# A change to a kernel

A Trainium2 kernel in Tile for eight cores. Each change is traced through the code before it is run; then its result is given, and at the end why.

## The inputs

From the reference program:

~~~python
D_MODEL = 1024
BATCH = 1
SEQ = 256
DEPTH = 2
HGRN_HEADS = 8
HGRN_EXPAND = 128
HGRN_VDIM = 128
HGRN_KEY_WIDTH = HGRN_HEADS * HGRN_EXPAND
HGRN_VAL_WIDTH = HGRN_HEADS * HGRN_VDIM
HGRN_SCALE = HGRN_EXPAND ** -0.5
CHUNK = 64
F_MIN = 1e-6
CONV_CH = D_MODEL
CONV_K = 3
D_FF = 2816
N_EXPERTS = 8
TOP_K = 2
EPS = 1e-6
N_DENSE = (DEPTH + 1) // 2
N_MOE = DEPTH // 2
IN_SPLITS = (HGRN_KEY_WIDTH, HGRN_KEY_WIDTH, HGRN_VAL_WIDTH, HGRN_VAL_WIDTH,
             CONV_CH, CONV_CH, CONV_CH, D_MODEL, D_MODEL)
IN_WIDTH = sum(IN_SPLITS)
kernel_name = "hgrn2_shortconv_gated_merge_moe"
_drawn_inputs = setup_float32
def setup_float32(seed: int = 0) -> dict:
    key = jax.random.key(0)
    ks = jax.random.split(key, 20)
    nrm = lambda k, shape, fan_in: jax.random.normal(k, shape, jnp.float32) * (fan_in ** -0.5)
    gain = lambda k, shape: 1.0 + 0.05 * jax.random.normal(k, shape, jnp.float32)
    return {
        "x": jax.random.normal(ks[0], (BATCH, SEQ, D_MODEL), jnp.float32),
        "w_in": nrm(ks[1], (DEPTH, D_MODEL, IN_WIDTH), D_MODEL),
        "lower_bounds": 0.1 * jax.random.normal(ks[2], (DEPTH, HGRN_KEY_WIDTH), jnp.float32),
        "hgrn_norm_w": gain(ks[3], (DEPTH, HGRN_VDIM)),
        "conv_w": nrm(ks[4], (DEPTH, CONV_K, CONV_CH), CONV_K),
        "w_proj_hgrn": nrm(ks[5], (DEPTH, HGRN_VAL_WIDTH, D_MODEL), HGRN_VAL_WIDTH),
        "w_proj_conv": nrm(ks[6], (DEPTH, CONV_CH, D_MODEL), CONV_CH),
        "w_out": nrm(ks[7], (DEPTH, D_MODEL, D_MODEL), D_MODEL),
        "norm_mix": gain(ks[8], (DEPTH, D_MODEL)),
        "norm_ffn": gain(ks[9], (DEPTH, D_MODEL)),
        "dense_w1": nrm(ks[10], (N_DENSE, D_MODEL, D_FF), D_MODEL),
        "dense_w3": nrm(ks[11], (N_DENSE, D_MODEL, D_FF), D_MODEL),
        "dense_w2": nrm(ks[12], (N_DENSE, D_FF, D_MODEL), D_FF),
        "router_w": nrm(ks[13], (N_MOE, D_MODEL, N_EXPERTS), D_MODEL),
        "expert_w1": nrm(ks[14], (N_MOE, N_EXPERTS, D_MODEL, D_FF), D_MODEL),
        "expert_w3": nrm(ks[15], (N_MOE, N_EXPERTS, D_MODEL, D_FF), D_MODEL),
        "expert_w2": nrm(ks[16], (N_MOE, N_EXPERTS, D_FF, D_MODEL), D_FF),
        "final_norm": gain(ks[17], (D_MODEL,)),
    }
def setup_float32(seed=0):
    import zlib
    import numpy as np
    out = dict(_drawn_inputs(seed))
    spreads = {}
    factors = {'lower_bounds': 4.987}
    for name, (base, spread) in spreads.items():
        noise = np.random.default_rng([zlib.crc32(name.encode()), seed]).standard_normal(out[name].shape)
        drawn = base * np.exp(spread * noise) if base else spread * noise
        out[name] = __import__('jax').numpy.asarray(drawn.astype(out[name].dtype))
    for name, factor in factors.items():
        out[name] = (out[name] * factor).astype(out[name].dtype)
    return out
def setup_inputs():
    return {k: jnp.asarray(v).astype(jnp.bfloat16) for k, v in setup_float32(0).items()}
~~~

## The kernel

This version passes the check below. Parts that the changes do not touch are left out, as marked.

~~~python
import math
import numpy as np
import concourse.bass as bass
from concourse import mybir
BF = mybir.dt.bfloat16
F32 = mybir.dt.float32
H = mybir.dt.float16
AF = mybir.ActivationFunctionType
ALU = mybir.AluOpType
GROUPS = [list(range(8))]
T = 256
EPS = 1e-6
SCALE = 128 ** -0.5
EMAX = 1e17
NRING = 26
NE = 53
OFF = [0, 0, 1, 3, 6, 10, 15, 21]
def input_shard_spec():
    c = ("core_a", "core_b", "hbm")
    return {
        "lower_bounds": (None, c),
        "conv_w": (None, None, c),
# ... lines 23 to 33 left out
def decay_matrix():
    e = np.zeros((128, 128 + 2 * NE), np.float32)
    def pre(c, n):
        v = np.zeros(128, np.float32)
        v[64 * c:64 * c + n] = 1
        return v
    for t in range(128):
        c, b, s = t // 64, (t % 64) // 8, t % 8
        e[:, t] = pre(c, 8 * b + s + 1) - pre(c, 8 * b + 4)
    for c in range(2):
        o = 128 + c * NE
        for i in range(1, 8):
            for j in range(i):
                e[:, o + OFF[i] + j] = pre(c, 8 * i) - pre(c, 8 * j + 4)
        for b in range(8):
            e[:, o + 28 + b] = pre(c, 8 * b + 4) - pre(c, 8 * b)
            e[:, o + 36 + b] = pre(c, 8 * b + 4)
            e[:, o + 44 + b] = pre(c, 64) - pre(c, 8 * b + 4)
        e[:, o + 52] = pre(c, 64)
    return e
def kernel(tc, ins, outs):
    nc = tc.nc
    out = outs[0][0]
    s_ = np.arange(64)
    dm = ((s_[:, None] // 8 == s_[None, :] // 8) & (s_[:, None] <= s_[None, :])).astype(np.float32)
    z_ = np.zeros((64, 64), np.float32)
    dm = np.tile(np.block([[dm, z_], [z_, dm]]), (1, 2))
    ident = np.eye(128, dtype=np.float32)
    tri = np.triu(np.ones((128, 128), np.float32), 1)
    iota = np.broadcast_to(np.arange(256, dtype=np.float32)[None, :], (128, 256))
    NC_ = 128 + 128 + 2 * NE + 256 + 128 + 256
    O_E, O_DM, O_TRI, O_IO = 128, 362, 618, 746
    consts = np.concatenate([ident, decay_matrix(), dm, tri, iota], axis=1).astype(np.float16)
    cdram = nc.inline_tensor(np.ascontiguousarray(consts))
    ctx = [
        tc.sbuf_pool(name="const", bufs=1),
        tc.sbuf_pool(name="wts", bufs=1),
        tc.sbuf_pool(name="act", bufs=1),
        tc.psum_pool(name="psum", bufs=8),
    ]
    cp, wp, ap, pp = [c.__enter__() for c in ctx]
    def ps(shape, dtype=F32):
        return pp.tile(shape, dtype, name="ps", tag="ps")
    def big(name, dtype=H, shape=(128, 8, 256)):
        return ap.tile(list(shape), dtype, name=name, tag="b4", bufs=3)
    def t1(name, dtype=F32):
        return ap.tile([128, 256], dtype, name=name, tag="t1", bufs=8)
    xt = big("xt", BF, (128, 2, 1024))
    xsrc = ins["x"][0].rearrange("(k p) c -> p k c", p=128)
    cst = cp.tile([64, 128], BF, name="cst")
    nc.vector.memset(cst[:], 0.0)
    cc_ = cp.tile([128, NC_], H, name="cc_")
    for tb in range(2):
        nc.scalar.dma_start(out=xt[:, tb], in_=xsrc[:, tb])
    nc.scalar.dma_start(out=cc_[:], in_=cdram[:])
    nc.scalar.preload_act_table_set("natural_log_exp_and_others")
    nc.sync.dma_start(out=cst[0:16, :], in_=ins["norm_mix"].rearrange("l (k p) -> (l k) p", p=128))
    nc.sync.dma_start(out=cst[40:42, :], in_=ins["hgrn_norm_w"][:, :])
    nc.sync.dma_start(out=cst[42:48, :], in_=ins["conv_w"].rearrange("l j c -> (l j) c"))
    pid = nc.sync.partition_id()
    xo_t = ap.tile([128, 2, 128], BF, name="xo_t")
    cst2 = cp.tile([4, 128], BF, name="cst2")
    def own_loads():
        nc.sync.dma_start(out=cst2[0:2, :], in_=ins["norm_ffn"][:, bass.ds(pid * 128, 128)])
        nc.sync.dma_start(out=cst2[2:4, :], in_=ins["norm_mix"][:, bass.ds(pid * 128, 128)])
        nc.sync.dma_start(out=xo_t[:], in_=xsrc[:, :, bass.ds(pid * 128, 128)])
    wt = {}
    queue = []
    def wtile():
        return wp.tile([128, 2048], BF, name="w", tag="w", bufs=NRING)
    def q_mixer(l):
        wv = ins["w_in"][l].rearrange("(k p) (g c) -> p k g c", p=128, g=9)
        srcs = {g: wv[:, :, g, bass.ds(pid * 128, 128)] for g in range(9)}
        for n in ("w_proj_conv", "w_proj_hgrn", "w_out"):
            srcs[n] = ins[n][l].rearrange("(k p) c -> p k c", p=128)
        for a, b in ((1, 0), (2, 3), (6, 4), (5, 8), (7, "w_proj_conv"), ("w_proj_hgrn", "w_out")):
            def go(a=a, b=b, t=[]):
                t.append(wtile())
                wt[l, a] = t[0][:, 0:1024].rearrange("p (k c) -> p k c", k=8)
                return nc.sync.dma_start(out=wt[l, a], in_=srcs[a])
            def go2(b=b, t=go.__defaults__[2]):
                wt[l, b] = t[0][:, 1024:2048].rearrange("p (k c) -> p k c", k=8)
                return nc.sync.dma_start(out=wt[l, b], in_=srcs[b])
            queue.extend([go, go2])
    def q_dense():
        for nm in ("dense_w1", "dense_w3"):
            src = ins[nm][0].rearrange("(k p) c -> p k c", p=128)
            for k0, n in ((0, 4), (4, 4)):
                def go(nm=nm, src=src, k0=k0, n=n):
                    t = wtile()
                    v = t[:, 0:n * 352].rearrange("p (k c) -> p k c", k=n)
                    for k in range(n):
                        wt[nm, k0 + k] = v[:, k, :]
                    return nc.sync.dma_start(out=v, in_=src[:, k0:k0 + n])
                queue.append(go)
        def go_a():
            t = wtile()
            v = t[:].rearrange("p (k c) -> p k c", k=2)
            wt["dense_w2", 0], wt["dense_w2", 1] = v[:, 0], v[:, 1]
            return nc.sync.dma_start(out=v, in_=ins["dense_w2"][0, 0:256].rearrange("(k p) c -> p k c", p=128))
        def go_b():
            t = wtile()
            wt["dense_w2", 2] = t[:, 0:1024]
            return nc.sync.dma_start(out=t[0:96, 0:1024], in_=ins["dense_w2"][0, 256:352])
# ... lines 138 to 141 left out
                def go(j=j, n=n):
                    t = wtile()
                    v = t[:].rearrange("p (k c) -> p k c", k=8)
                    wt[n, j] = v
                    return nc.sync.dma_start(out=v, in_=ins[n][0, 0].rearrange("(k p) c -> p k c", p=128)[:, :, j * 256:(j + 1) * 256])
                queue.append(go)
            def go2(j=j):
                t = wtile()
                v = t[:].rearrange("p (k c) -> p k c", k=2)
                wt["expert_w2", j] = v
                return nc.sync.dma_start(out=v, in_=ins["expert_w2"][0, 0, j * 256:(j + 1) * 256, :].rearrange("(k p) c -> p k c", p=128))
# ... lines 153 to 157 left out
    def behind(i, *gates, kind=None):
        for g in gates:
            tc.add_manual_dep(i.ins, g.ins.name,
                              mybir.DependencyInfo(kind or mybir.DependencyClass.Sync, mybir.DependencyReason.DATA),
                              reason="order")
        return i
    NOSYNC = mybir.DependencyClass.NoSync
    def exp_table(gate):
        behind(nc.scalar.preload_act_table_set("natural_log_exp_and_others"), gate, kind=NOSYNC)
    def silu_table(gate):
        behind(nc.scalar.preload_act_table_set("silu_and_others"), gate, kind=NOSYNC)
    def keep_warm(n, prev):
        t = ps([128, 512])
        for _ in range(n):
            behind(nc.tensor.matmul(t[:], lhsT=onesb[:], rhs=warm[:], start=True, stop=True), prev, kind=NOSYNC)
    def release(n, gate=None):
        for _ in range(min(n, len(queue))):
            d = queue.pop(0)()
            if gate is not None:
                behind(d, gate)
                gate = None
    release(4)
    own_loads()
    rw = cp.tile([128, 8], BF, name="rw")
    nc.sync.dma_start(out=rw[:], in_=ins["router_w"][0])
    ohh = cp.tile([128, 8], H, name="ohh")
    nc.sync.dma_start(out=ohh[:], in_=cdram[bass.ds(pid, 1), 0:8].to_broadcast([128, 8]))
    fwb = cp.tile([128, 128], BF, name="fwb")
    nc.sync.dma_start(out=fwb[:], in_=ins["final_norm"][bass.ds(pid * 128, 128)].unsqueeze(0).to_broadcast([128, 128]))
    lbb = cp.tile([128, 2, 128], BF, name="lbb")
    nc.sync.dma_start(out=lbb[:], in_=ins["lower_bounds"][:, :].unsqueeze(0).to_broadcast([128, 2, 128]))
    release(8)
    idh = cc_[:, 0:128]
    trih = cc_[:, O_TRI:O_TRI + 128]
    iot = cc_[:, O_IO:O_IO + 256]
    idb = cp.tile([128, 128], BF, name="idb")
    nc.vector.tensor_copy(idb[:], idh)
    idf = cp.tile([128, 128], F32, name="idf")
    nc.vector.tensor_copy(idf[:], idh)
    Eh = cc_[:, O_E:O_E + 128 + 2 * NE]
    En = cp.tile([128, 128 + 2 * NE], H, name="En")
    nc.gpsimd.tensor_scalar_mul(En[:], Eh, -1.0)
    dmask = cp.tile([128, 256], mybir.dt.uint16, name="dmask")
    nc.gpsimd.tensor_copy(dmask[:], cc_[:, O_DM:O_DM + 256])
    scA = cp.tile([128, 2, 128], H, name="scA")
    nc.gpsimd.memset(scA[:], 0.0)
    scB = cp.tile([128, 2, 128], H, name="scB")
    nc.gpsimd.memset(scB[:], 0.0)
    kST = cp.tile([128, 3, 128], BF, name="kST")
    nc.gpsimd.memset(kST[:], 0.0)
    warm = cp.tile([128, 512], BF, name="warm")
    nc.vector.memset(warm[:], 0.0)
    zrow = warm[0:1, :]
    oneh = cp.tile([128, 8], F32, name="oneh")
    onesh = cp.tile([128, 128], H, name="onesh")
    nc.vector.memset(onesh[:], 1.0)
    onef = cp.tile([128, 128], F32, name="onef")
    nc.vector.memset(onef[:], 1.0)
    onesb = cp.tile([128, 128], BF, name="onesb")
    nc.vector.memset(onesb[:], 1.0)
    epsb = cp.tile([128, 1], F32, name="epsb")
    nc.vector.memset(epsb[:], EPS)
    lnsc = cp.tile([128, 1], F32, name="lnsc")
    nc.vector.memset(lnsc[:], math.log(SCALE))
    kk = cp.tile([128, 4, 8, 64], BF, name="kk")
    nc.gpsimd.memset(kk[:], 0.0)
    vp = cp.tile([128, 258], H, name="vp")
    nc.gpsimd.memset(vp[:, 0:2], 0.0)
    hT0 = big("hT0")
    ssq = ap.tile([128, 2], F32, name="ssq")
    junk = big("junk", BF, (128, 2, 1024))
    for tb in range(2):
# ... lines 230 to 233 left out
        for tb in range(2):
# ... lines 235 to 240 left out
    cw = cp.tile([128, 64], F32, name="cw")
# ... lines 242 to 247 left out
    x_own = ap.tile([128, 256], F32, name="x_own")
    def own_x():
        po = ps([128, 256], BF)
        for tb in range(2):
            nc.tensor.transpose(po[:, tb * 128:(tb + 1) * 128], xo_t[:, tb, :], idb[:])
        nc.vector.tensor_copy(x_own[:], po[:])
        pc2 = ps([128, 4], BF)
        nc.tensor.transpose(pc2[:], cst2[:], idb[0:4, 0:4])
        nc.vector.tensor_copy(cw[:, 50:54], pc2[:])
    def late_constants(gate):
        behind(nc.vector.tensor_copy(oneh[:], ohh[:]), gate)
        rwh = cp.tile([128, 8], H, name="rwh")
        nc.vector.tensor_copy(rwh[:], rw[:])
        lbd = cp.tile([128, 128], F32, name="lbd")
        lb_b = cp.tile([128, 128], F32, name="lb_b")
        omlb_b = cp.tile([128, 128], F32, name="omlb_b")
        behind(nc.vector.tensor_sub(lbd[:], lbb[:, 0], lbb[:, 1]), gate)
        nc.vector.tensor_scalar_min(lbd[:], lbd[:], 80.0)
        nc.scalar.activation(lbd[:], lbd[:], AF.Exp)
        nc.scalar.activation(lbd[:], lbd[:], AF.Ln, bias=1.0)
        nc.scalar.activation(lb_b[:], lbd[:], AF.Exp, scale=-1.0)
        nc.vector.tensor_scalar(omlb_b[:], lb_b[:], -1.0, 1.0, ALU.mult, ALU.add)
        omlb_h = cp.tile([128, 128], H, name="omlb_h")
        nc.vector.tensor_copy(omlb_h[:], omlb_b[:])
        return rwh, lb_b, omlb_b, omlb_h
    cdiag = {}
    def conv_diags(l):
        for j in range(3):
            d = cp.tile([128, 128], H, name=f"cdg{l}{j}")
            nc.gpsimd.tensor_scalar_mul(d[:], idh, cw[:, 42 + 3 * l + j:43 + 3 * l + j])
            cdiag[l, j] = d
    conv_diags(0)
    RW = 148
    class Exchange:
        def __init__(self, *names):
            self.buf = {n: ap.tile([128, 8, RW if n[0] == "x" else 128], F32, name=n, tag="rx_" + n, bufs=1) for n in names}
            self.names = names
            self.cm = tc.collective(replica_groups=GROUPS, shared_outs=[b[:] for b in self.buf.values()], sems=len(names))
            self.c = self.cm.__enter__()
        def send(self, name, src, w, **pattern):
            g = self.buf[name][:, :, 0:w]
            sem = self.c.sems[self.names.index(name)]
            n = self.c.remote_dma_broadcast_einops(g, src, remote_sem=sem, **pattern)
            self.c.wait_inc(sem, n, acquire=[self.buf[name][:]])
            return g
        def ag(self, name, src, w):
            return self.send(name, src, w, repeat="R p f -> S p R f")
        def a2a(self, name, src, w):
            return self.send(name, src, w, rearrange="R p S f -> S p R f")
        def close(self):
            self.cm.__exit__(None, None, None)
    def act_rstd(dst, src, n):
        lnt = ap.tile(list(dst.shape), F32, name="lnt", tag="lnt", bufs=2)
        nc.scalar.activation(lnt[:], src, AF.Ln, bias=epsb[:], scale=1.0 / n)
        return nc.scalar.activation(dst, lnt[:], AF.Exp, scale=-0.5)
    rs_exp = []
    def token_rstd(ss):
        rs = ap.tile([128, 2], F32, name="rs")
        rs_exp.append(act_rstd(rs[:], ss, 1024))
        return rs
    def bc_rstd(rs):
        rh = ap.tile([128, 2], H, name="rh")
        rl = ap.tile([128, 2], F32, name="rl")
        nc.vector.tensor_copy(rh[:], rs[:])
        nc.vector.tensor_sub(rl[:], rs[:], rh[:])
        dg = ap.tile([128, 2, 2, 128], H, name="dg", tag="t1", bufs=8)
        prs = ps([128, 256])
        for tb in range(2):
# ... lines 316 to 321 left out
        def copy():
            rb = ap.tile([128, 256], F32, name="rb")
            nc.scalar.copy(rb[:], prs[:])
            return rb
        return copy
    pe_last = [None]
    def mm8(w, g):
        p = ps([128, 256])
        for k in range(8):
            pe_last[0] = nc.tensor.matmul(p[:], lhsT=w[:, k, :], rhs=g[:, k, 0:256], start=(k == 0), stop=(k == 7))
        return p
    def send_x(ex, name, wcol):
        m = ap.tile([128, 130], F32, name="xmsg")
        nc.vector.tensor_scalar_mul(m[:, 0:128].bitcast(H), x_own[:], cw[:, wcol:wcol + 1])
        xsq = ap.tile([128, 256], BF, name="xsq")
        nc.scalar.activation(xsq[:], x_own[:], AF.Square)
        pss = ps([128, 2])
        for tb in range(2):
            pe = nc.tensor.matmul(pss[:, tb:tb + 1], lhsT=xsq[:, tb * 128:(tb + 1) * 128], rhs=onesb[:, 0:1],
                             start=(tb == 0), stop=(tb == 1))
        sent = nc.vector.tensor_copy(m[:, 128:130], pss[:])
        g = ex.ag(name, m[:], 130)
        release(2, sent)
        keep_warm(11, pe)
        ss = ap.tile([128, 2], F32, name="ss")
        gate = nc.vector.tensor_reduce(ss[:], g[:, :, 128:130].rearrange("p r b -> p b r"), mybir.AxisListType.X, ALU.add)
        return g[:, :, 0:128].bitcast(H), ss, gate
    def mixer(l, hT, ss, ex, extra=lambda: None):
        rs = token_rstd(ss[:])
        nrs = ap.tile([128, 2], F32, name="nrs")
        nc.vector.tensor_scalar_mul(nrs[:], rs[:], -1.0)
        def tproj(g):
            p = ps([128, 2, 128])
            for tb in range(2):
                for k in range(8):
                    nc.tensor.matmul(p[:, tb], lhsT=hT[:, k, tb * 128:(tb + 1) * 128], rhs=wt[l, g][:, k, :],
                                     start=(tb == 0 and k == 0), stop=(tb == 1 and k == 7))
            return p
# ... lines 360 to 362 left out
        ef = ap.tile([128, 2, 128], F32, name="ef", tag="t1", bufs=8)
        for tb in range(2):
# ... lines 365 to 368 left out
        Lf = ap.tile([128, 2, 128], F32, name="Lf", tag="t1", bufs=8)
        nc.scalar.activation(Lf[:], ef[:], AF.Ln, bias=1.0)
        sgf = ap.tile([128, 2, 128], F32, name="sgf")
        lh = ap.tile([128, 2, 128], H, name="lh")
        ll = ap.tile([128, 2, 128], H, name="ll")
        LMIN = math.log(1e-6)
# ... lines 375 to 377 left out
        else:
            le = ap.tile([128, 2, 128], F32, name="le", tag="t1", bufs=8)
# ... lines 380 to 386 left out
        r2 = ap.tile([128, 256], F32, name="r2")
        nc.gpsimd.tensor_mul(r2[:], rb[:], rb[:])
        pV = tproj(2)
        V = ap.tile([128, 2, 128], H, name="V")
        eq = ap.tile([128, 2, 128], F32, name="eq")
        for tb in range(2):
# ... lines 393 to 398 left out
        kt = ap.tile([128, 2, 128], H, name="kt")
# ... lines 400 to 403 left out
        for tb in range(2):
            nc.tensor.transpose(pkt[:, tb], kt[:, tb], idh)
        pg = mm8(wt[l, 3], hT)
        eN = ap.tile([128, 2, 128], F32, name="eN")
        eP = ap.tile([128, 2, 128], F32, name="eP")
        ge = ap.tile([128, 4, NE], F32, name="ge")
        el = ap.tile([128, 4], F32, name="el")
# ... lines 411 to 418 left out
        kd = ap.tile([128, 256], BF, name="kd")
        qd = ap.tile([128, 256], BF, name="qd")
        q1 = ap.tile([128, 256], BF, name="q1")
        kS = ap.tile([128, 256], BF, name="kS")
        qs = ap.tile([128, 256], BF, name="qs")
        nc.vector.tensor_mul(two(kd), eN[:], pkt[:])
        qh = ap.tile([128, 2, 128], H, name="qh")
        for tb in range(2):
            nc.vector.scalar_tensor_tensor(qh[:, tb], pq[:, tb], rs[:, tb:tb + 1], eq[:, tb], ALU.mult, ALU.mult)
        pqt = ps([128, 2, 128], H)
        for tb in range(2):
# ... lines 430 to 433 left out
        def block_keys(eng, i):
            eng.tensor_mul(kk[:, :, i, 0:8 * i].rearrange("p c (j s) -> p c j s", s=8), kd4[:, :, 0:i, :],
                           ge[:, :, OFF[i]:OFF[i] + i].unsqueeze(3).to_broadcast([128, 4, i, 8]))
# ... lines 437 to 446 left out
        for tb in range(2):
            nc.scalar.mul(V[:, tb], pV[:, tb], rs[:, tb:tb + 1])
        pk = ps([128, 2, 128], BF)
        for tb in range(2):
# ... lines 451 to 455 left out
        for tb in range(2):
# ... lines 457 to 462 left out
        Sf = ap.tile([128, 2, 128], F32, name="Sf")
        Sb = ap.tile([128, 3, 128], H, name="Sb")
# ... lines 465 to 489 left out
        for i, sc in enumerate((scB, scA)):
            for tb in range(2):
                nc.tensor.matmul(pO[:, tb * 128:(tb + 1) * 128], lhsT=V[:, tb], rhs=sc[:, tb],
                                 start=(i == 0 and tb == 0), stop=False)
        ut = t1("ut")
        nc.vector.tensor_mul(ut[:], pu[:], r2[:])
        nc.vector.tensor_mul(vp[:, 2:258], ut[:], pb[:])
        for c in range(1, 4):
            nc.tensor.matmul(pO[:, c * 64:(c + 1) * 64], lhsT=Sb[:, c - 1, :], rhs=qs[:, c * 64:(c + 1) * 64],
                             start=False, stop=(c == 3))
        o2 = ap.tile([128, 256], BF, name="o2")
        nc.scalar.activation(o2[:], pO[:], AF.Square)
        pN = ps([128, 256])
        nc.tensor.matmul(pN[:], lhsT=onesb[:], rhs=o2[:], start=True, stop=True)
        pcg = mm8(wt[l, 5], hT)
        ct = t1("ct")
        nc.vector.tensor_mul(ct[:], pcg[:], rb[:])
        pcv = ps([128, 256])
        for j in range(3):
            nc.tensor.matmul(pcv[:], lhsT=cdiag[l, j][:], rhs=vp[:, j:j + 256], start=(j == 0), stop=(j == 2))
        ccm = ap.tile([128, 128], F32, name="ccm")
        nc.vector.tensor_mul(ccm[:].bitcast(H), ct[:], pcv[:])
        ccg = ex.ag("ccg", ccm[:], 128).bitcast(H)
        ro = t1("ro")
        act_rstd(ro[:], pN[:], 128)
        on = t1("on")
        nc.vector.tensor_mul(on[:], pO[:], sgw[:])
        om = ap.tile([128, 128], F32, name="om")
        sent = nc.vector.tensor_mul(om[:].bitcast(H), on[:], ro[:])
        og = ex.ag("og", om[:], 128).bitcast(H)
        release(2, sent)
        extra()
        zm = ap.tile([128, 512], F32, name="zm")
        for i, g in enumerate((8, 7)):
            p = mm8(wt[l, g], hT)
            nc.vector.tensor_mul(zm[:, i * 256:(i + 1) * 256], p[:], rb[:])
        nc.scalar.activation(zm[:], zm[:], AF.Exp, scale=-1.0)
        nc.vector.tensor_scalar_min(zm[:], zm[:], EMAX)
        nc.scalar.activation(zm[:], zm[:], AF.Ln, bias=1.0)
        nc.scalar.activation(zm[:], zm[:], AF.Exp, scale=-1.0)
        pyb = mm8(wt[l, "w_proj_conv"], ccg)
        mb = t1("mb")
        nc.vector.tensor_mul(mb[:], pyb[:], zm[:, 0:256])
        pya = mm8(wt[l, "w_proj_hgrn"], og)
        ya = pe_last[0]
        ma = t1("ma")
        nc.vector.tensor_mul(ma[:], pya[:], zm[:, 256:512])
        mm = ap.tile([128, 128], F32, name="mm")
        sent = nc.vector.tensor_add(mm[:].bitcast(H), ma[:], mb[:])
        mg = ex.ag("mg", mm[:], 128).bitcast(H)
        release(2, sent)
        keep_warm(9, ya)
        pw = mm8(wt[l, "w_out"], mg)
        nc.vector.tensor_add(x_own[:], x_own[:], pw[:])
        return gate_e
    ex = Exchange("ccg", "og", "mg", "xa", "yr", "xb")
    gate = mixer(0, hT0, ssq, ex, own_x)
    rwh, lb_b, omlb_b, omlb_h = late_constants(gate)
    conv_diags(1)
    hT, ss, gate = send_x(ex, "xa", 50)
    release(4, gate)
    rs = token_rstd(ss[:])
    silu_table(rs_exp[-1])
    rb = None
    gf = ap.tile([128, 3, 256], H, name="gf")
    for fb in range(3):
        n = 128 if fb < 2 else 96
        pab = []
        for nm in ("dense_w1", "dense_w3"):
            p = ps([128, 256])
            for k in range(8):
                nc.tensor.matmul(p[0:n], lhsT=wt[nm, k][:, fb * 128:fb * 128 + n], rhs=hT[:, k, 0:256],
                                 start=(k == 0), stop=(k == 7))
            pab.append(p)
        if fb == 0:
            rb = bc_rstd(rs)()
        za = t1("za")
# ... lines 567 to 571 left out
    ys = ap.tile([128, 8, 128], F32, name="ys", tag="b4", bufs=3)
    for dp in range(4):
# ... lines 574 to 585 left out
    yr = ex.a2a("yr", ys[:], 128).bitcast(H)
    release(2, last)
    keep_warm(10, pe)
    py = ps([128, 256])
# ... lines 590 to 594 left out
    hT, ss, gate = send_x(ex, "xb", 53)
    ex.close()
    release(8, gate)
    ex = Exchange("ccg", "og", "mg", "xa", "yr", "xc")
    mixer(1, hT, ss, ex)
    MW = 148
    msgf = ap.tile([128, 2, MW // 2], F32, name="msg")
    nc.vector.memset(msgf[:, :, 64:], 0.0)
    msg = msgf[:].rearrange("p b c -> p (b c)").bitcast(H).rearrange("p (b c) -> p b c", b=2)
    xsq = ap.tile([128, 256], BF, name="xsq")
    nc.scalar.activation(xsq[:], x_own[:], AF.Square)
    xw = ap.tile([128, 256], H, name="xw")
    xwl = ap.tile([128, 256], H, name="xwl")
# ... lines 608 to 610 left out
    for tb in range(2):
        nc.tensor.transpose(ptk[:, tb], xw[:, tb * 128:(tb + 1) * 128], idh)
    plg = ps([128, 2, 16])
    for tb in range(2):
        nc.tensor.matmul(plg[:, tb, 8:9], lhsT=xsq[:, tb * 128:(tb + 1) * 128], rhs=onesb[:, 0:1], start=(tb == 0), stop=False)
    for i, part in enumerate((xw, xwl)):
        for tb in range(2):
            pe = nc.tensor.matmul(plg[:, tb, 0:8], lhsT=part[:, tb * 128:(tb + 1) * 128], rhs=rwh[:],
                                  start=False, stop=(i == 1 and tb == 1))
    nc.vector.tensor_copy(msg[:, :, 0:128], ptk[:])
    sent = nc.vector.tensor_copy(msgf[:, :, 64:73], plg[:, :, 0:9])
    xk = ex.ag("xa", msgf[:].rearrange("p b c -> p (b c)"), MW)
    release(2, sent)
    def zeroed():
        t = ps([128, 2, 256])
        nc.tensor.matmul(t[:].rearrange("p a b -> p (a b)"), lhsT=zrow[:, 0:128], rhs=zrow, start=True, stop=True)
        return t
    px1 = ps([128, 2, 128])
    for tb in range(2):
        nc.tensor.transpose(px1[:, tb], x_own[:, tb * 128:(tb + 1) * 128], idf[:])
    x1t = ap.tile([128, 2, 128], F32, name="x1t")
    nc.scalar.copy(x1t[:], px1[:])
    keep_warm(5, pe)
    pab = [zeroed() for _ in range(3)]
    acc = [zeroed() for _ in range(2)]
    xk4 = xk.bitcast(H).rearrange("p r (b c) -> p r b c", b=2)
    xkf = xk.rearrange("p r (b c) -> p r b c", b=2)
    ls = ap.tile([128, 2, 9], F32, name="ls")
    gate = nc.vector.tensor_reduce(ls[:], xkf[:, :, :, 64:73].rearrange("p r b c -> p b c r"), mybir.AxisListType.X, ALU.add)
    release(40, gate)
    rt = ap.tile([128, 2], F32, name="rt")
    act_rstd(rt[:].unsqueeze(2), ls[:, :, 8:9], 1024)
    m8 = ap.tile([128, 2, 8], F32, name="m8")
    for tb in range(2):
        nc.vector.max(m8[:, tb], ls[:, tb, 0:8])
    lmul = ap.tile([128, 2, 8], F32, name="lmul")
    nc.vector.tensor_mul(lmul[:], ls[:, :, 0:8], oneh[:].unsqueeze(1).to_broadcast([128, 2, 8]))
    gw = ap.tile([128, 8, 2], F32, name="gw")
    lo = gw[:, 0]
    nc.vector.tensor_reduce(lo, lmul[:], mybir.AxisListType.X, ALU.add)
    m0, m1 = m8[:, :, 0], m8[:, :, 1]
    selh = ap.tile([128, 2], H, name="selh")
# ... lines 653 to 655 left out
    nc.vector.tensor_add(gw[:, 1], m0, m1)
    nc.vector.scalar_tensor_tensor(gw[:, 2], lo, -2.0, gw[:, 1], ALU.mult, ALU.add)
    nc.vector.tensor_mul(gw[:, 2], gw[:, 2], rt[:])
    nc.vector.tensor_scalar_min(gw[:, 2], gw[:, 2], 80.0)
# ... lines 660 to 663 left out
    ppos = ps([128, 4])
    nc.tensor.matmul(ppos[:, 0:1], lhsT=trih, rhs=selh[:, 0:1], start=True, stop=False)
    nc.tensor.matmul(ppos[:, 1:2], lhsT=onesh[:], rhs=selh[:, 0:1], start=False, stop=False)
    nc.tensor.matmul(ppos[:, 1:2], lhsT=trih, rhs=selh[:, 1:2], start=False, stop=False)
    nc.tensor.matmul(ppos[:, 2:3], lhsT=onesh[:], rhs=selh[:, 0:1], start=False, stop=False)
    nc.tensor.matmul(ppos[:, 2:3], lhsT=onesh[:], rhs=selh[:, 1:2], start=False, stop=True)
    pos = ap.tile([128, 4], F32, name="pos")
    nc.vector.tensor_copy(pos[:, 0:3], ppos[:, 0:3])
    cnt = ap.tile([128, 2], mybir.dt.int32, name="cnt")
    nc.vector.tensor_scalar_max(cnt[:, 0:1], pos[:, 2:3], 64.0)
    n1 = nc.tensor.value_load(cnt[0:1, 0:1], min_val=64, max_val=256)
    r1 = nc.tensor.shape_register(0)
    mv = nc.tensor.move_shape([r1], [[(1, n1)]])
    def after_mv(i):
        tc.add_manual_dep(i.ins, mv.ins.name,
                          mybir.DependencyInfo(mybir.DependencyClass.NoSync, mybir.DependencyReason.DATA), reason="shape")
    dyn = lambda a: a.shape_from_register(r1)
    S = ap.tile([128, 2, 256], BF, name="S")
    xn = big("xn", BF, (128, 2, 1024))
    xnv = lambda tb, a, b: xn[:, tb].rearrange("p (r c) -> p r c", r=8)[:, a:b]
    nc.scalar.mul(xnv(0, 0, 8), xk4[:, :, 0, 0:128], rt[:, 0:1])
    nc.scalar.mul(xnv(1, 0, 4), xk4[:, 0:4, 1, 0:128], rt[:, 1:2])
    Sg = ap.tile([128, 2, 256], H, name="Sg")
    for tb in range(2):
        nc.vector.tensor_scalar(S[:, tb], iot, pos[:, tb:tb + 1], self_[:, tb:tb + 1], ALU.is_equal, ALU.mult)
    nc.vector.tensor_scalar_mul(xnv(1, 4, 8), xk4[:, 4:8, 1, 0:128], rt[:, 1:2])
    he = big("he", BF)
    for kp in range(4):
        pgt = (pab + acc)[kp]
        for i in range(2):
            for tb in range(2):
                after_mv(nc.tensor.matmul(dyn(pgt[:, i]), lhsT=xn[:, tb, (2 * kp + i) * 128:(2 * kp + i + 1) * 128], rhs=dyn(S[:, tb]),
                                          start=(i == 0 and tb == 0), stop=(i == 1 and tb == 1)))
        if kp % 2:
            nc.scalar.copy(he[:, 2 * kp:2 * kp + 2], pgt[:])
        else:
            nc.vector.tensor_copy(he[:, 2 * kp:2 * kp + 2], pgt[:])
    ges = {}
    def up(fb):
        j, s_i = divmod(fb, 2)
        pt = pab[fb % 3]
        for w_i, nm in enumerate(("expert_w1", "expert_w3")):
            for k in range(8):
                after_mv(nc.tensor.matmul(dyn(pt[:, w_i]), lhsT=wt[nm, j][:, k, s_i * 128:(s_i + 1) * 128],
                                          rhs=dyn(he[:, k]), start=(k == 0 and w_i == 0), stop=(k == 7 and w_i == 1)))
        sl = t1("sl")
        i = nc.scalar.activation(sl[:], pt[:, 0], AF.Silu)
        ges[fb] = ap.tile([128, 256], BF, name="ge_", tag="ge_", bufs=4)
        nc.vector.tensor_mul(ges[fb][:], sl[:], pt[:, 1])
        return i
    def down(fb):
        j, s_i = divmod(fb, 2)
        for d in range(8):
            after_mv(nc.tensor.matmul(dyn(acc[d // 2][:, d % 2]), lhsT=wt["expert_w2", j][:, s_i, d * 128:(d + 1) * 128],
                                      rhs=dyn(ges[fb][:]), start=(fb == 0 and d % 2 == 0), stop=(fb == 21 and d % 2 == 1)))
    LAG = 2
    for fb in range(22):
        last = up(fb)
        if fb == 1:
            acc += [zeroed() for _ in range(2)]
        if fb == 4:
            for tb in range(2):
                nc.vector.tensor_scalar(Sg[:, tb], iot, pos[:, tb:tb + 1], gw[:, 5, tb:tb + 1], ALU.is_equal, ALU.mult)
            pst = ps([128, 2, 256], H)
            for tb in range(2):
                for sb_ in range(2):
                    nc.tensor.transpose(pst[:, sb_, tb * 128:(tb + 1) * 128], Sg[:, tb, sb_ * 128:(sb_ + 1) * 128], idh)
            SgT = ap.tile([128, 2, 256], H, name="SgT")
            nc.vector.tensor_copy(SgT[:], pst[:])
        if fb >= LAG:
            down(fb - LAG)
    exp_table(last)
    for fb in range(22 - LAG, 22):
        down(fb)
    yT = big("yT")
    yb = big("yb", H, (128, 2, 1024))
    for i in range(4):
        if i % 2:
            nc.scalar.copy(yT[:, 2 * i:2 * i + 2], acc[i][:])
        else:
            nc.vector.tensor_copy(yT[:, 2 * i:2 * i + 2], acc[i][:])
        pyt = ps([128, 2, 256], H)
        for h in range(2):
            for sb_ in range(2):
                nc.tensor.transpose(pyt[:, sb_, h * 128:(h + 1) * 128], yT[:, 2 * i + h, sb_ * 128:(sb_ + 1) * 128], idh)
        if i % 2:
            nc.vector.tensor_copy(yb[:, :, i * 256:(i + 1) * 256], pyt[:])
        else:
            nc.scalar.copy(yb[:, :, i * 256:(i + 1) * 256], pyt[:])
    ys = ap.tile([128, 8, 128], F32, name="ys", tag="b4", bufs=3)
    for dp in range(4):
        p = ps([128, 2, 256])
        for i in range(2):
            d = 2 * dp + i
            for sb_ in range(2):
                pe = nc.tensor.matmul(p[:, i], lhsT=yb[:, sb_, d * 128:(d + 1) * 128], rhs=SgT[:, sb_],
                                 start=(i == 0 and sb_ == 0), stop=(i == 1 and sb_ == 1))
        if dp % 2:
            nc.scalar.copy(ys[:, 2 * dp:2 * dp + 2].bitcast(H), p[:])
        else:
            nc.vector.tensor_copy(ys[:, 2 * dp:2 * dp + 2].bitcast(H), p[:])
    yr = ex.a2a("yr", ys[:], 128).bitcast(H)
    keep_warm(12, pe)
    pfin = ps([128, 2, 128])
    for tb in range(2):
        for r in range(8):
            nc.tensor.matmul(pfin[:, tb], lhsT=yr[:, r, tb * 128:(tb + 1) * 128], rhs=idh,
                             start=(r == 0 and tb == 0), stop=(r == 7 and tb == 1))
    fin = ap.tile([128, 2, 128], F32, name="fin")
    nc.vector.tensor_add(fin[:], x1t[:], pfin[:])
    m2f = ap.tile([128, 2, 66], F32, name="msg2")
    nc.vector.memset(m2f[:, :, 64:66], 0.0)
    msg2 = m2f[:].rearrange("p b c -> p (b c)").bitcast(H).rearrange("p (b c) -> p b c", b=2)
    fsq = ap.tile([128, 2, 128], F32, name="fsq")
    for tb in range(2):
        nc.scalar.activation(fsq[:, tb], fin[:, tb], AF.Square, accum_out=m2f[:, tb, 64:65])
    nc.vector.tensor_mul(msg2[:, :, 0:128], fin[:], fwb[:].unsqueeze(1).to_broadcast([128, 2, 128]))
    xf = ex.ag("xc", m2f[:].rearrange("p b c -> p (b c)"), 132)
    ex.close()
    xf4 = xf.bitcast(H).rearrange("p r (b c) -> p r b c", b=2)
    xff = xf.rearrange("p r (b c) -> p r b c", b=2)
    fs = ap.tile([128, 2, 1], F32, name="fs")
    nc.vector.tensor_reduce(fs[:], xff[:, :, :, 64:65].rearrange("p r b c -> p b c r"), mybir.AxisListType.X, ALU.add)
    rf = ap.tile([128, 2], F32, name="rf")
    act_rstd(rf[:].unsqueeze(2), fs[:], 1024)
    ot = big("ot", BF, (128, 2, 1024))
    for tb in range(2):
        o3 = ot[:, tb].rearrange("p (r c) -> p r c", r=8)
        if tb:
            nc.scalar.mul(o3, xf4[:, :, tb, 0:128], rf[:, tb:tb + 1])
        else:
            nc.vector.tensor_scalar_mul(o3, xf4[:, :, tb, 0:128], rf[:, tb:tb + 1])
        nc.sync.dma_start(out=out[tb * 128:(tb + 1) * 128, :], in_=ot[:, tb])
    for c in reversed(ctx):
        c.__exit__(None, None, None)
~~~

## The check

Each version is built for the chip and then run in the instruction-level simulator with its race detector on. The run must end, and the outputs must be finite and agree with the reference within bounds. A version can fail by a data race, a semaphore race, a deadlock, NaN or inf, wrong values, a read of memory that it has not written, or a refusal by the build. The simulator fills memory that was never written with NaN and refuses most reads of bytes that still belong to an earlier tile. Tile gives a tile its slot at its first write; tiles of one tag take their slots in the order in which the code first writes them, while other ready work may be reordered; a deadlock over slots is found when the kernel is built.

## Change 1, to the kernel above

~~~diff
--- before.py
+++ after.py
@@ -64,6 +64,15 @@
     NC_ = 128 + 128 + 2 * NE + 256 + 128 + 256
     O_E, O_DM, O_TRI, O_IO = 128, 362, 618, 746
     consts = np.concatenate([ident, decay_matrix(), dm, tri, iota], axis=1).astype(np.float16)
+    q_ = np.arange(128)
+    fold = np.zeros((128, 2, 32), np.float32)
+    for g2 in range(2):
+        fold[q_, g2, 16 * g2 + q_ % 16] = 1
+    same = ((q_[:, None] // 64 == q_[None, :] // 64) & (q_[:, None] % 16 == q_[None, :] % 16)).astype(np.float32)
+    sel = np.zeros((128, 128), np.float32)
+    sel[q_ // 16 % 4, q_] = 1
+    cdram2 = nc.inline_tensor(np.ascontiguousarray(
+        np.concatenate([fold.reshape(128, 64), same, sel], axis=1).astype(np.float16)))
     cdram = nc.inline_tensor(np.ascontiguousarray(consts))
     ctx = [
         tc.sbuf_pool(name="const", bufs=1),
@@ -105,7 +114,7 @@
         wv = ins["w_in"][l].rearrange("(k p) (g c) -> p k g c", p=128, g=9)
         srcs = {g: wv[:, :, g, bass.ds(pid * 128, 128)] for g in range(9)}
         for n in ("w_proj_conv", "w_proj_hgrn", "w_out"):
-            srcs[n] = ins[n][l].rearrange("(k p) c -> p k c", p=128)
+            srcs[n] = ins[n][l].rearrange("(p k) c -> p k c", k=8)
         for a, b in ((1, 0), (2, 3), (6, 4), (5, 8), (7, "w_proj_conv"), ("w_proj_hgrn", "w_out")):
             def go(a=a, b=b, t=[]):
                 t.append(wtile())
@@ -182,8 +191,10 @@
     nc.sync.dma_start(out=rw[:], in_=ins["router_w"][0])
     ohh = cp.tile([128, 8], H, name="ohh")
     nc.sync.dma_start(out=ohh[:], in_=cdram[bass.ds(pid, 1), 0:8].to_broadcast([128, 8]))
-    fwb = cp.tile([128, 128], BF, name="fwb")
-    nc.sync.dma_start(out=fwb[:], in_=ins["final_norm"][bass.ds(pid * 128, 128)].unsqueeze(0).to_broadcast([128, 128]))
+    fwr = cp.tile([4, 256], BF, name="fwr")
+    nc.sync.dma_start(out=fwr[:], in_=ins["final_norm"].rearrange("(g f) -> g f", g=4))
+    cs2 = cp.tile([128, 320], H, name="cs2")
+    nc.sync.dma_start(out=cs2[:], in_=cdram2[:])
     lbb = cp.tile([128, 2, 128], BF, name="lbb")
     nc.sync.dma_start(out=lbb[:], in_=ins["lower_bounds"][:, :].unsqueeze(0).to_broadcast([128, 2, 128]))
     release(8)
@@ -269,7 +280,14 @@
         nc.vector.tensor_scalar(omlb_b[:], lb_b[:], -1.0, 1.0, ALU.mult, ALU.add)
         omlb_h = cp.tile([128, 128], H, name="omlb_h")
         nc.vector.tensor_copy(omlb_h[:], omlb_b[:])
-        return rwh, lb_b, omlb_b, omlb_h
+        samef = cp.tile([128, 128], F32, name="samef")
+        nc.gpsimd.tensor_copy(samef[:], cs2[:, 64:192])
+        selb = cp.tile([4, 128], BF, name="selb")
+        nc.gpsimd.tensor_copy(selb[:], cs2[0:4, 192:320])
+        place = cp.tile([128, 8, 128], H, name="place")
+        nc.gpsimd.tensor_mul(place[:], idh.unsqueeze(1).to_broadcast([128, 8, 128]),
+                             ohh[:].unsqueeze(2).to_broadcast([128, 8, 128]))
+        return rwh, lb_b, omlb_b, omlb_h, samef, selb, place
     cdiag = {}
     def conv_diags(l):
         for j in range(3):
@@ -280,18 +298,21 @@
     RW = 148
     class Exchange:
         def __init__(self, *names):
-            self.buf = {n: ap.tile([128, 8, RW if n[0] == "x" else 128], F32, name=n, tag="rx_" + n, bufs=1) for n in names}
+            self.buf = {n: ap.tile([128, 8, (RW if n in ("xa", "xb") else 128)], F32, name=n, tag="rx_" + n, bufs=1) for n in names}
             self.names = names
             self.cm = tc.collective(replica_groups=GROUPS, shared_outs=[b[:] for b in self.buf.values()], sems=len(names))
             self.c = self.cm.__enter__()
-        def send(self, name, src, w, **pattern):
-            g = self.buf[name][:, :, 0:w]
+        def send(self, name, src, w, g=None, **pattern):
+            g = self.buf[name][:, :, 0:w] if g is None else g
             sem = self.c.sems[self.names.index(name)]
             n = self.c.remote_dma_broadcast_einops(g, src, remote_sem=sem, **pattern)
             self.c.wait_inc(sem, n, acquire=[self.buf[name][:]])
             return g
         def ag(self, name, src, w):
             return self.send(name, src, w, repeat="R p f -> S p R f")
+        def ag_rows(self, name, src):
+            return self.send(name, src[:].rearrange_multi_partition("(a k) f -> a k f", k=8), 128,
+                             repeat="R a k f -> S (R a) k f")
         def a2a(self, name, src, w):
             return self.send(name, src, w, rearrange="R p S f -> S p R f")
         def close(self):
@@ -509,14 +530,14 @@
             nc.tensor.matmul(pcv[:], lhsT=cdiag[l, j][:], rhs=vp[:, j:j + 256], start=(j == 0), stop=(j == 2))
         ccm = ap.tile([128, 128], F32, name="ccm")
         nc.vector.tensor_mul(ccm[:].bitcast(H), ct[:], pcv[:])
-        ccg = ex.ag("ccg", ccm[:], 128).bitcast(H)
+        ccg = ex.ag_rows("ccg", ccm).bitcast(H)
         ro = t1("ro")
         act_rstd(ro[:], pN[:], 128)
         on = t1("on")
         nc.vector.tensor_mul(on[:], pO[:], sgw[:])
         om = ap.tile([128, 128], F32, name="om")
         sent = nc.vector.tensor_mul(om[:].bitcast(H), on[:], ro[:])
-        og = ex.ag("og", om[:], 128).bitcast(H)
+        og = ex.ag_rows("og", om).bitcast(H)
         release(2, sent)
         extra()
         zm = ap.tile([128, 512], F32, name="zm")
@@ -536,7 +557,7 @@
         nc.vector.tensor_mul(ma[:], pya[:], zm[:, 256:512])
         mm = ap.tile([128, 128], F32, name="mm")
         sent = nc.vector.tensor_add(mm[:].bitcast(H), ma[:], mb[:])
-        mg = ex.ag("mg", mm[:], 128).bitcast(H)
+        mg = ex.ag_rows("mg", mm).bitcast(H)
         release(2, sent)
         keep_warm(9, ya)
         pw = mm8(wt[l, "w_out"], mg)
@@ -544,7 +565,7 @@
         return gate_e
     ex = Exchange("ccg", "og", "mg", "xa", "yr", "xb")
     gate = mixer(0, hT0, ssq, ex, own_x)
-    rwh, lb_b, omlb_b, omlb_h = late_constants(gate)
+    rwh, lb_b, omlb_b, omlb_h, samef, selb, place = late_constants(gate)
     conv_diags(1)
     hT, ss, gate = send_x(ex, "xa", 50)
     release(4, gate)
@@ -625,11 +646,12 @@
         t = ps([128, 2, 256])
         nc.tensor.matmul(t[:].rearrange("p a b -> p (a b)"), lhsT=zrow[:, 0:128], rhs=zrow, start=True, stop=True)
         return t
-    px1 = ps([128, 2, 128])
-    for tb in range(2):
-        nc.tensor.transpose(px1[:, tb], x_own[:, tb * 128:(tb + 1) * 128], idf[:])
-    x1t = ap.tile([128, 2, 128], F32, name="x1t")
-    nc.scalar.copy(x1t[:], px1[:])
+    x1h = ap.tile([128, 256], H, name="x1h")
+    nc.scalar.copy(x1h[:], x_own[:])
+    pfw = ps([128, 256])
+    nc.tensor.matmul(pfw[:], lhsT=selb[:], rhs=fwr[:], start=True, stop=True)
+    fwb = cp.tile([128, 256], F32, name="fwb")
+    nc.scalar.copy(fwb[:], pfw[:])
     keep_warm(5, pe)
     pab = [zeroed() for _ in range(3)]
     acc = [zeroed() for _ in range(2)]
@@ -670,14 +692,20 @@
     pos = ap.tile([128, 4], F32, name="pos")
     nc.vector.tensor_copy(pos[:, 0:3], ppos[:, 0:3])
     cnt = ap.tile([128, 2], mybir.dt.int32, name="cnt")
+    c2 = ap.tile([128, 1], F32, name="c2")
     nc.vector.tensor_scalar_max(cnt[:, 0:1], pos[:, 2:3], 64.0)
+    nc.vector.tensor_scalar(c2[:], pos[:, 2:3], 128.0, 448.0, ALU.is_gt, ALU.mult)
+    nc.vector.tensor_scalar_add(cnt[:, 1:2], c2[:], 64.0)
     n1 = nc.tensor.value_load(cnt[0:1, 0:1], min_val=64, max_val=256)
-    r1 = nc.tensor.shape_register(0)
-    mv = nc.tensor.move_shape([r1], [[(1, n1)]])
+    n2 = nc.tensor.value_load(cnt[0:1, 1:2], min_val=64, max_val=512)
+    r1, r2_ = nc.tensor.shape_register(0), nc.tensor.shape_register(1)
+    mv = nc.tensor.move_shape([r1, r2_], [[(1, n1)], [(1, n2)]])
     def after_mv(i):
         tc.add_manual_dep(i.ins, mv.ins.name,
                           mybir.DependencyInfo(mybir.DependencyClass.NoSync, mybir.DependencyReason.DATA), reason="shape")
+        return i
     dyn = lambda a: a.shape_from_register(r1)
+    dyn2 = lambda a: a.shape_from_register(r2_)
     S = ap.tile([128, 2, 256], BF, name="S")
     xn = big("xn", BF, (128, 2, 1024))
     xnv = lambda tb, a, b: xn[:, tb].rearrange("p (r c) -> p r c", r=8)[:, a:b]
@@ -699,6 +727,7 @@
         else:
             nc.vector.tensor_copy(he[:, 2 * kp:2 * kp + 2], pgt[:])
     ges = {}
+    flat = lambda t: t[:].rearrange("p a b -> p (a b)")
     def up(fb):
         j, s_i = divmod(fb, 2)
         pt = pab[fb % 3]
@@ -713,9 +742,13 @@
         return i
     def down(fb):
         j, s_i = divmod(fb, 2)
-        for d in range(8):
-            after_mv(nc.tensor.matmul(dyn(acc[d // 2][:, d % 2]), lhsT=wt["expert_w2", j][:, s_i, d * 128:(d + 1) * 128],
-                                      rhs=dyn(ges[fb][:]), start=(fb == 0 and d % 2 == 0), stop=(fb == 21 and d % 2 == 1)))
+        w2 = wt["expert_w2", j][:, s_i]
+        for h in range(2):
+            nc.tensor.matmul(flat(acc[h]), lhsT=ges[fb][:, 0:128], rhs=w2[:, h * 512:(h + 1) * 512],
+                             start=(fb == 0), stop=(fb == 21))
+        for h in range(2):
+            after_mv(nc.tensor.matmul(dyn2(flat(acc[2 + h])), lhsT=ges[fb][:, 128:256], rhs=dyn2(w2[:, h * 512:(h + 1) * 512]),
+                                      start=(fb == 0), stop=(fb == 21)))
     LAG = 2
     for fb in range(22):
         last = up(fb)
@@ -728,71 +761,67 @@
             for tb in range(2):
                 for sb_ in range(2):
                     nc.tensor.transpose(pst[:, sb_, tb * 128:(tb + 1) * 128], Sg[:, tb, sb_ * 128:(sb_ + 1) * 128], idh)
-            SgT = ap.tile([128, 2, 256], H, name="SgT")
-            nc.vector.tensor_copy(SgT[:], pst[:])
+            SgT = ap.tile([128, 256], H, name="SgT")
+            SgU = ap.tile([128, 256], BF, name="SgU")
+            nc.vector.tensor_copy(SgT[:], pst[:, 0])
+            nc.vector.tensor_copy(SgU[:], pst[:, 1])
         if fb >= LAG:
             down(fb - LAG)
     exp_table(last)
+    py = [ps([128, 512]) for _ in range(4)]
+    place2 = place[:].rearrange("p r c -> p (r c)")
+    for tb in range(2):
+        for h in range(2):
+            nc.tensor.matmul(py[2 * tb + h][:], lhsT=x1h[:, tb * 128:(tb + 1) * 128], rhs=place2[:, h * 512:(h + 1) * 512],
+                             start=True, stop=False)
     for fb in range(22 - LAG, 22):
         down(fb)
-    yT = big("yT")
-    yb = big("yb", H, (128, 2, 1024))
-    for i in range(4):
-        if i % 2:
-            nc.scalar.copy(yT[:, 2 * i:2 * i + 2], acc[i][:])
-        else:
-            nc.vector.tensor_copy(yT[:, 2 * i:2 * i + 2], acc[i][:])
-        pyt = ps([128, 2, 256], H)
-        for h in range(2):
-            for sb_ in range(2):
-                nc.tensor.transpose(pyt[:, sb_, h * 128:(h + 1) * 128], yT[:, 2 * i + h, sb_ * 128:(sb_ + 1) * 128], idh)
-        if i % 2:
-            nc.vector.tensor_copy(yb[:, :, i * 256:(i + 1) * 256], pyt[:])
-        else:
-            nc.scalar.copy(yb[:, :, i * 256:(i + 1) * 256], pyt[:])
+    yb = ap.tile([128, 2, 512], H, name="yb")
+    yu = ap.tile([128, 2, 512], BF, name="yu")
+    nc.vector.tensor_copy(yb[:, 0], flat(acc[0]))
+    nc.scalar.copy(yb[:, 1], flat(acc[1]))
+    nc.vector.tensor_copy(yu[:, 0], flat(acc[2]))
+    nc.scalar.copy(yu[:, 1], flat(acc[3]))
+    for h in range(2):
+        for tb in range(2):
+            nc.tensor.matmul(py[2 * tb + h][:], lhsT=SgT[:, tb * 128:(tb + 1) * 128], rhs=yb[:, h], start=False, stop=False)
     ys = ap.tile([128, 8, 128], F32, name="ys", tag="b4", bufs=3)
-    for dp in range(4):
-        p = ps([128, 2, 256])
-        for i in range(2):
-            d = 2 * dp + i
-            for sb_ in range(2):
-                pe = nc.tensor.matmul(p[:, i], lhsT=yb[:, sb_, d * 128:(d + 1) * 128], rhs=SgT[:, sb_],
-                                 start=(i == 0 and sb_ == 0), stop=(i == 1 and sb_ == 1))
-        if dp % 2:
-            nc.scalar.copy(ys[:, 2 * dp:2 * dp + 2].bitcast(H), p[:])
-        else:
-            nc.vector.tensor_copy(ys[:, 2 * dp:2 * dp + 2].bitcast(H), p[:])
-    yr = ex.a2a("yr", ys[:], 128).bitcast(H)
-    keep_warm(12, pe)
-    pfin = ps([128, 2, 128])
-    for tb in range(2):
-        for r in range(8):
-            nc.tensor.matmul(pfin[:, tb], lhsT=yr[:, r, tb * 128:(tb + 1) * 128], rhs=idh,
-                             start=(r == 0 and tb == 0), stop=(r == 7 and tb == 1))
-    fin = ap.tile([128, 2, 128], F32, name="fin")
-    nc.vector.tensor_add(fin[:], x1t[:], pfin[:])
-    m2f = ap.tile([128, 2, 66], F32, name="msg2")
-    nc.vector.memset(m2f[:, :, 64:66], 0.0)
-    msg2 = m2f[:].rearrange("p b c -> p (b c)").bitcast(H).rearrange("p (b c) -> p b c", b=2)
-    fsq = ap.tile([128, 2, 128], F32, name="fsq")
-    for tb in range(2):
-        nc.scalar.activation(fsq[:, tb], fin[:, tb], AF.Square, accum_out=m2f[:, tb, 64:65])
-    nc.vector.tensor_mul(msg2[:, :, 0:128], fin[:], fwb[:].unsqueeze(1).to_broadcast([128, 2, 128]))
-    xf = ex.ag("xc", m2f[:].rearrange("p b c -> p (b c)"), 132)
+    ysh = ys[:].rearrange("p a b -> p (a b)").bitcast(H)
+    for h in range(2):
+        for tb in range(2):
+            q = 2 * tb + h
+            pe = after_mv(nc.tensor.matmul(dyn2(py[q][:]), lhsT=SgU[:, tb * 128:(tb + 1) * 128], rhs=dyn2(yu[:, h]),
+                                           start=False, stop=True))
+            if tb:
+                nc.scalar.copy(ysh[:, q * 512:(q + 1) * 512], py[q][:])
+            else:
+                nc.vector.tensor_copy(ysh[:, q * 512:(q + 1) * 512], py[q][:])
+    yr = ex.send("yr", ys[:].rearrange("p a b -> p (a b)"), 128, g=ex.buf["yr"][:].rearrange("p a b -> p (a b)"),
+                 rearrange="R (S p) f -> S (R p) f")
+    keep_warm(9, pe)
+    yrv = yr.bitcast(H).rearrange("p (t g f) -> p t g f", t=2, g=4)
+    pf2 = ps([128, 256])
+    for q in range(4):
+        for g2 in range(2):
+            nc.tensor.matmul(pf2[32 * q:32 * q + 32], lhsT=cs2[:, 32 * g2:32 * g2 + 32], rhs=yrv[:, q // 2, q % 2 * 2 + g2],
+                             start=(g2 == 0), stop=(g2 == 1))
+    fsq = ap.tile([128, 256], F32, name="fsq")
+    fss = ap.tile([128, 1], F32, name="fss")
+    nc.scalar.activation(fsq[:], pf2[:], AF.Square, accum_out=fss[:])
+    fin = ap.tile([128, 256], F32, name="fin")
+    nc.vector.tensor_mul(fin[:], pf2[:], fwb[:])
+    pss = ps([128, 1])
+    nc.tensor.matmul(pss[:], lhsT=samef[:], rhs=fss[:], start=True, stop=True)
+    rf = ap.tile([128, 1], F32, name="rf")
+    act_rstd(rf[:], pss[:], 1024)
+    msg2 = ap.tile([128, 128], F32, name="msg2")
+    nc.vector.tensor_scalar_mul(msg2[:].bitcast(BF), fin[:], rf[:])
+    ot = ex.send("xc", msg2[:].rearrange_multi_partition("(t g p) f -> t g p f", t=2, g=4), 128,
+                 g=ex.buf["xc"][:, :, 0:128].rearrange("p (t g) f -> p t g f", t=2),
+                 repeat="R t g p f -> S (R p) t g f")
     ex.close()
-    xf4 = xf.bitcast(H).rearrange("p r (b c) -> p r b c", b=2)
-    xff = xf.rearrange("p r (b c) -> p r b c", b=2)
-    fs = ap.tile([128, 2, 1], F32, name="fs")
-    nc.vector.tensor_reduce(fs[:], xff[:, :, :, 64:65].rearrange("p r b c -> p b c r"), mybir.AxisListType.X, ALU.add)
-    rf = ap.tile([128, 2], F32, name="rf")
-    act_rstd(rf[:].unsqueeze(2), fs[:], 1024)
-    ot = big("ot", BF, (128, 2, 1024))
-    for tb in range(2):
-        o3 = ot[:, tb].rearrange("p (r c) -> p r c", r=8)
-        if tb:
-            nc.scalar.mul(o3, xf4[:, :, tb, 0:128], rf[:, tb:tb + 1])
-        else:
-            nc.vector.tensor_scalar_mul(o3, xf4[:, :, tb, 0:128], rf[:, tb:tb + 1])
-        nc.sync.dma_start(out=out[tb * 128:(tb + 1) * 128, :], in_=ot[:, tb])
+    ob = ot.bitcast(BF).rearrange("p t g f -> p t (g f)")
+    nc.sync.dma_start(out=out[0:128, :], in_=ob[:, 0])
+    nc.scalar.dma_start(out=out[128:256, :], in_=ob[:, 1])
     for c in reversed(ctx):
         c.__exit__(None, None, None)
~~~

### Trace

1. The hunks, in order.
- `cdram2`: new DRAM constant of 64 + 128 + 128 = 320 columns.
- `q_mixer`: the three projection weights use row order `(p k)`.
- Loads: `fwb` gives way to `fwr` [4,256] and `cs2` [128,320].
- `late_constants`: adds `samef`, `selb` and `place`.
- `Exchange`: `xc` shrinks to 128 columns; `send` takes `g`; `ag_rows` is new. `ccg`, `og` and `mg` use it.
- `x1h`, `pfw` and a wider `fwb` replace `px1` and `x1t`.
- `c2`, `n2`, `r2_` and `dyn2` are added.
- `down` puts slots on partitions. `SgT` is split into `SgT` and `SgU`.
- Tail: four `py` banks; `yb` and `yu` are plain `ap` tiles; `yr` is split by token, then fold, norm, and an `xc` gather.

2. Does `ag_rows` agree with the new weight order? Source partition c = 8a + k lands at partition 16R + a, slot k. Its global row is 128R + 8a + k = 8(16R + a) + k. The weight view `"(p k) c -> p k c", k=8` has row 8p + k at partition p. `mm8` pairs `w[:, k, :]` with `g[:, k, 0:256]`, so they agree. The source pattern steps partitions in a later dimension, and the Trainium skill's DMA page warns that DGE takes partitions from dim 0 only. The dedicated `rearrange_multi_partition` may divide it; its body is not printed, so this stays an unproved risk.

3. Does the dynamic width leave stale data? Count 100 gives `c2` = 0 and `cnt[:,1]` = 64; count 140 gives 448 + 64 = 512. Both lie within `min_val=64, max_val=512`. At 64, `acc[2]` and `acc[3]` receive columns 0 to 63; the rest stays at the zeros of `acc += [zeroed() for _ in range(2)]`, emitted at fb 1, before `down(0)` at fb 2. `SgU` is zero there because selected positions stay below 128. `acc[0]` held gather data, but `down(0)` overwrites all 512 columns with `start=(fb == 0)`. Middle trips accumulate, and fb 21 closes the groups.

4. Can PSUM slots deadlock? During the loop `pab` holds 3, `acc` 4 and `pst` 1, which is 8. `py` needs 4 after `up(21)`: `pst` is released by the `SgT`/`SgU` copies, and the three `pab` banks by the Silu and `ges` reads. None of those reads depends on `py`. Then `acc` 4 + `py` 4 = 8. The later `keep_warm`, `pf2` and `pss` tiles follow the evacuation of `acc` and `py`. No cycle appears.

5. Tail values. `place[c,r,c']` is identity times the core's one-hot, so each core adds its own `x1h` slice at columns 128·pid. For `py[2*tb+h]` the start is the residual matmul; the others use `start=False`. `yr` sends 16 tokens per half to each S, received at partition 16R + p. `fold` maps row 16R + p to 16·g2 + p; output row 32q + 16·g2 + p equals 64t + 16g + p. Each q occupies its own quadrant, so its `start` clears only its own bits by the skill's zero-region rule. `same` sums the four g rows of one token, and `sel` picks final-norm row g. Gathered rows land at token 16R + p with columns `(g f)`. The values are consistent.

6. Operands. GpSimd touches only SBUF (`cs2`, `idh`, `ohh`). `fss` is written by `accum_out` before `pss` reads it. `fwr`, `cs2` and `ohh` are DMA-loaded before use. All moving operands are at most 512 wide. These close.

7. Does SBUF space hold? `place` and the untagged `yb`, `yu` are new permanent slots, whereas the old `yT`, `yb` and `ot` lived in tag `b4`. Bytes per partition after the change, omitting padding, tiny tiles and left-out lines:
- `wts`: 26 × 4096 = 106496.
- `b4` 12288, `t1` 8192, `lnt` 2048: 22528.
- Exchange buffers: `ccg`, `og`, `mg`, `yr`, `xc` 5 × 4096 and `xa`, `xb` 2 × 4736: 29952.
Subtotal 158976.

8. Const pool: `cst` 256, `cc_` 2004, `cst2` 256, `fwr` 512, `cs2` 640, `lbb` 512, `idb` 256, `idf` 512, `En` 468, `dmask` 512, `scA`/`scB` 1024, `kST` 768, `warm` 1024, `onesh`/`onef`/`onesb` 1024, `kk` 4096, `vp` 516, `cw` 256, `lbd`/`lb_b`/`omlb_b` 1536, `omlb_h` 256, six `cdg` 1536, `samef` 512, `selb` 256, `place` 2048, `fwb` 1024. Sum 21804.

9. Remaining act tiles, all distinct names with one buffer unless stated:
- `xo_t` 512, `x_own` 1024, `rb` 1024, `xmsg` 520, `xsq` 512: 3592.
- `sgf` 1024, `lh` 512, `ll` 512, `r2` 1024, `V` 512, `eq` 1024, `kt` 512: 5120.
- `eN`/`eP` 2048, `ge` 848, `kd`/`qd`/`q1`/`kS`/`qs` 2560, `qh` 512: 5968.
- `Sf` 1024, `Sb` 768, `o2` 512, `ccm` 512, `om` 512, `zm` 2048, `mm` 512: 5888.
- `gf` 1536, `msg` 592, `xw`/`xwl` 1024, `x1h` 512: 3664.
- `S`/`Sg` 2048, `SgT`/`SgU` 1024, `ge_` 4 × 512 = 2048, `yb`/`yu` 4096: 9216.
- `fsq`/`fin` 2048, `msg2` 512: 2560.
Sum 36008.

10. Total 158976 + 21804 + 36008 = 216788. The Trainium skill's SBUF page gives 224 KiB less a 16 KiB descriptor scratch, about 208 KiB = 212992. The excess is at least 3796 bytes. Is the same sum consistent with the passing kernel? Undoing the change: −4736 for const, −4096 for `yb`/`yu`, +640 for `xc`, +512 for `x1t`, +16 for `msg2`, giving 209124. That fits by 3868 bytes, less than one further 4096-byte ring slot, which suits `NRING = 26` sitting at the edge. All four pools stay open to the end, so no region returns before the new tiles need it.

11. Forecast. The arithmetic and ordering of the new tail hold. The multi-partition source is only a possible fault. The space excess occurs on every schedule and is met first, at the build. The doubt left is whether the full scratch is reserved here. A refusal for lack of SBUF space is expected.

Verdict before the run: the build refuses it (chance of passing: 27 in 100).

### Result

The version was refused by the build.

~~~text
ValueError: Not enough space for pool "act" with 87.1875 kb per partition, max_allocated=0 in MemoryType.SB. There was 82.3125 kb per partition left
Pool allocated at kernel.py:99
~~~

## Trying a fix

Step 10 found this fault. Pool `act` asks for 87.1875 kb where 82.3125 kb are left: 4992 bytes too many. Sharing `b4` slots saves 4096 through `yb` and `yu`; sharing `t1` slots saves 2048 through `fsq` and `fin`. Both tags already have those slots.

~~~diff
--- before.py
+++ after.py
@@ -777,6 +777,6 @@
     for fb in range(22 - LAG, 22):
         down(fb)
-    yb = ap.tile([128, 2, 512], H, name="yb")
-    yu = ap.tile([128, 2, 512], BF, name="yu")
+    yb = big("yb", H, (128, 2, 512))
+    yu = big("yu", BF, (128, 2, 512))
     nc.vector.tensor_copy(yb[:, 0], flat(acc[0]))
     nc.scalar.copy(yb[:, 1], flat(acc[1]))
@@ -806,8 +806,8 @@
             nc.tensor.matmul(pf2[32 * q:32 * q + 32], lhsT=cs2[:, 32 * g2:32 * g2 + 32], rhs=yrv[:, q // 2, q % 2 * 2 + g2],
                              start=(g2 == 0), stop=(g2 == 1))
-    fsq = ap.tile([128, 256], F32, name="fsq")
+    fsq = t1("fsq")
     fss = ap.tile([128, 1], F32, name="fss")
     nc.scalar.activation(fsq[:], pf2[:], AF.Square, accum_out=fss[:])
-    fin = ap.tile([128, 256], F32, name="fin")
+    fin = t1("fin")
     nc.vector.tensor_mul(fin[:], pf2[:], fwb[:])
     pss = ps([128, 1])
~~~

The request falls by 6144 bytes to 81.1875 kb, which leaves 1152 bytes free. In `b4`, `yb`, `yu` and `ys` follow the dense `ys`, `xn` and `he`, whose last uses come before them; `t1` holds only finished `sl` tiles by then. No cycle over slots appears. The multi-partition source patterns of `ag_rows` and the last send have not been tried yet and carry the remaining doubt. Chance of passing: 83 in 100.

The patched version passed the check.

The run confirms that the patched version builds and gives right values in the simulator; it was not run on a chip. The patch cures the fault for the check and keeps the whole change. By the arithmetic neither saving, 4096 or 2048 bytes, reaches 4992 alone, though no run tried one alone. No overlap is visibly given up: the earlier tiles in those slots are finished by data dependence already.

## Why change 1 failed

The deciding rule is Tile's slot rule: tiles of one tag share its slots, while a new name without a tag keeps its own, one here with the pool's `bufs=1`. The room left for `act` comes from the message. Before the change, `yT`, `yb` and `ot` lived in tag `b4`, and the smaller constants left about 2672 bytes spare. The change adds a net 4736 bytes in `const` and, counted without padding and tiny tiles, 2928 in `act`, 7664 in all.

On a chip. The build refuses this version, so no program exists and nothing reaches a chip.

The trace in hindsight. Steps 7 to 10 decided it, and their sums hold. Step 10 rightly said "at least 3796": the other 1196 bytes are mostly tiny tiles and padding. Its 3868 bytes of earlier headroom likewise shrink to about 2672. The assumed 16 KiB scratch agrees with the message within those 1196 bytes. Step 2's doubt over `rearrange_multi_partition` closes for the simulator only, since the patched version keeps those lines.

To carry over. When a change swaps tiles of a shared tag for untagged ones and adds constants, add up every pool in bytes: each new untagged name keeps its own slot or slots, and growth in an earlier pool reduces what the last one has left.
